# A change to a kernel

A Trainium2 kernel in raw Bass. Each change is traced through the code before it is run; then its result is given, and at the end why.

## The inputs

From the reference program:

~~~python
D_MODEL = 1024
BATCH = 1
SEQ = 128
DEPTH = 2
DEC_BATCH = 1
DEC_SEQ = 1024
PAST_LEN = 256
GRID_W = 64
N_EVEN = (DEPTH + 1) // 2
N_ODD = DEPTH // 2
MOD_CHUNKS = 6
EPS = 1e-6
CONV_DIM = D_MODEL // 2
CONV_W = 3
N_Q_HEADS = 8
N_KV_HEADS = 2
GQA_GROUP = N_Q_HEADS // N_KV_HEADS
HEAD_DIM = (D_MODEL // 2) // N_Q_HEADS
WINDOW = 128
ATTN_BLOCK = 128
ROPE_BASE = 10000.0
AB_IN = 3 * CONV_DIM + (N_Q_HEADS + 2 * N_KV_HEADS) * HEAD_DIM
AB_OUT = CONV_DIM + N_Q_HEADS * HEAD_DIM
GLA_HEADS = 4
GLA_DK = (D_MODEL // 2) // GLA_HEADS
GLA_DV = D_MODEL // GLA_HEADS
GLA_RANK = 16
GLA_GATE_NORM = 16.0
GLA_CHUNK = 64
GLA_IN = 2 * GLA_HEADS * GLA_DK + 2 * GLA_HEADS * GLA_DV + 2 * GLA_RANK
D_FF = 4 * D_MODEL
NEG_INF = -1e30
kernel_name = 'hybrid_diffusion_conv_swa_gla_step'
_drawn_inputs = setup_inputs
def setup_inputs(seed: int = 0) -> dict:
    key = jax.random.key(seed)
    ks = jax.random.split(key, 24)
    f32 = jnp.float32
    def nrm(k, shape, s):
        return jax.random.normal(k, shape, f32) * s
    return {
        'x_prompt': nrm(ks[0], (BATCH, SEQ, D_MODEL), 1.0),
        'x_sample': nrm(ks[1], (DEC_BATCH, DEC_SEQ, D_MODEL), 1.0),
        'cache_k': nrm(ks[2], (DEC_BATCH, N_EVEN, PAST_LEN, N_KV_HEADS, HEAD_DIM), 1.0),
        'cache_v': nrm(ks[3], (DEC_BATCH, N_EVEN, PAST_LEN, N_KV_HEADS, HEAD_DIM), 1.0),
        'state_fwd': nrm(ks[4], (DEC_BATCH, N_ODD, GLA_HEADS, GLA_DK, GLA_DV), 0.5),
        'state_bwd': nrm(ks[5], (DEC_BATCH, N_ODD, GLA_HEADS, GLA_DK, GLA_DV), 0.5),
        'c': nrm(ks[6], (DEC_BATCH, D_MODEL), 1.0),
        'c_ctx': nrm(ks[7], (D_MODEL,), 1.0),
        'mod_w': nrm(ks[8], (DEPTH, D_MODEL, MOD_CHUNKS * D_MODEL), D_MODEL ** -0.5),
        'mod_b': nrm(ks[9], (DEPTH, MOD_CHUNKS * D_MODEL), 0.02),
        'norm_g': 1.0 + nrm(ks[10], (DEPTH, 4, D_MODEL), 0.05),
        'ab_w_in': nrm(ks[11], (N_EVEN, D_MODEL, AB_IN), D_MODEL ** -0.5),
        'conv_w': nrm(ks[12], (N_EVEN, CONV_W, CONV_DIM), CONV_W ** -0.5),
        'attn_sink': nrm(ks[13], (N_EVEN, N_Q_HEADS), 1.0),
        'ab_w_out': nrm(ks[14], (N_EVEN, AB_OUT, D_MODEL), AB_OUT ** -0.5),
        'gla_w_in': nrm(ks[15], (N_ODD, D_MODEL, GLA_IN), D_MODEL ** -0.5),
        'gla_gate_w': nrm(ks[16], (N_ODD, 2, GLA_RANK, GLA_HEADS * GLA_DK), GLA_RANK ** -0.5),
        'gla_gate_b': nrm(ks[17], (N_ODD, 2, GLA_HEADS * GLA_DK), 0.1),
        'gla_norm_g': 1.0 + nrm(ks[18], (N_ODD, GLA_DV), 0.05),
        'gla_w_out': nrm(ks[19], (N_ODD, GLA_HEADS * GLA_DV, D_MODEL), (GLA_HEADS * GLA_DV) ** -0.5),
        'mlp_w1': nrm(ks[20], (DEPTH, D_MODEL, D_FF), D_MODEL ** -0.5),
        'mlp_w2': nrm(ks[21], (DEPTH, D_FF, D_MODEL), D_FF ** -0.5),
    }
def setup_inputs(seed=0):
    import zlib
    import numpy as np
    out = dict(_drawn_inputs(seed))
    spreads = {}
    factors = {'cache_k': 3.552,
     'cache_v': 3.131,
     'state_fwd': 25.86,
     'state_bwd': 29.274,
     'attn_sink': 8.0,
     'gla_norm_g': 8.595}
    for name, (base, spread) in spreads.items():
        noise = np.random.default_rng([zlib.crc32(name.encode()), seed]).standard_normal(out[name].shape)
        drawn = base * np.exp(spread * noise) if base else spread * noise
        out[name] = __import__('jax').numpy.asarray(drawn.astype(out[name].dtype))
    for name, factor in factors.items():
        out[name] = (out[name] * factor).astype(out[name].dtype)
    return out
~~~

## The kernel

This version passes the check below. Parts that the changes do not touch are left out, as marked.

~~~python
from contextlib import ExitStack, contextmanager
import numpy as np
import concourse.bass as bass
from concourse import mybir
ALU = mybir.AluOpType
ACT = mybir.ActivationFunctionType
F32 = mybir.dt.float32
F32R = mybir.dt.float32r
U8 = mybir.dt.uint8
AX_X = mybir.AxisListType.X
P = 128
D = 1024
DC = D // P
TILES = 9
# ... lines 15 to 17 left out
GN = GT * P
# ... lines 19 to 23 left out
HD = 64
# ... lines 25 to 28 left out
GH = 4
DV = 256
# ... lines 31 to 33 left out
GATE_NORM = 16.0
LEVELS = [64, 32, 16, 8, 4, 2, 1]
SLOTS = 4
# ... lines 37 to 46 left out
    def last(self, sem, lag=0):
# ... lines 48 to 51 left out
    def next(self, sem, n=1):
# ... lines 53 to 58 left out
        before = dict(self.n)
# ... lines 60 to 67 left out
def build(nc, io):
    base = 16512
    Q = TILES * D * 4
    RA, RB, RC, RD = (base + i * Q for i in range(4))
    RW = base + 4 * Q
    PANEL = D * 4
    RS = RW + 3 * SLOTS * PANEL
    RK = RS + 9248
    def at(name, shape, dt, offset):
        return nc.alloc_sbuf_tensor_at(name, shape, dt, offset=offset)
# ... lines 78 to 112 left out
    gq = at("gq", [P, TILES, GH, P], F32, RD)
    gk = at("gk", [P, TILES, GH, P], F32, RD + Q // 2)
# ... lines 115 to 146 left out
    st = [at(f"st{i}", [P, GH, DV], F32, w + 4096 * i) for i in range(2)]
    gap = [at(f"gap{i}", [P, 4, GH * P // 2], F32, o) for i, o in enumerate((w + 8192, w + 12288, w + 36864)[:3])]
    xx = [[at(f"xx{i}{x}", [P, GH, P], F32, w + 16384 + 4096 * i + 2048 * x) for x in range(2)] for i in range(2)]
    og = [at(f"og{i}", [P, D], F32, o) for i, o in enumerate((w + 45056, RS))]
# ... lines 151 to 153 left out
    att = [at(f"att{i}", [P, GH, P], F32, w + 32768 + 2048 * i) for i in range(2)]
    oo = [at(f"oo{i}", [P, D], F32, o) for i, o in enumerate((w + 36864, w + 32768))]
# ... lines 156 to 159 left out
    g_x = [at(f"g_x{i}", [P, TOK], F32, o) for i, o in enumerate((w + 32768, RA + 18432))]
    g_l = at("g_l", [P, TOK], F32, w + 37376)
# ... lines 162 to 167 stand in the diff
    rs4 = at("rs4", [P, TILES, 2, GH], F32, RK + 6304)
    k = RK
# ... lines 170 to 184 left out
    og_d = io["og_scratch"]
    with ExitStack() as ctx:
        ps = ctx.enter_context(nc.psum_tensor("ps", [P, 8, 512], F32))
        psf = ps[:, :, :].rearrange("p b n -> p (b n)")
        def sem(name):
            return ctx.enter_context(nc.semaphore(name))
# ... lines 191 to 259 left out
        og_out = [sem(f"og_out{i}") for i in range(2)]
        sp_gate = sem("sp_gate")
        og_in = [sem(f"og_in{i}") for i in range(2)]
# ... lines 263 to 272 left out
        d_ready = sem("d_ready")
        e_ready = sem("e_ready")
        xt_ready = sem("xt_ready")
        gram_ready = sem("gram_ready")
        gram_taken = sem("gram_taken")
        diag_ready = sem("diag_ready")
        khn_t = sem("khn_t")
        khn_ready = sem("khn_ready")
        ob_ready = sem("ob_ready")
        ob_taken = sem("ob_taken")
# ... lines 283 to 288 stand in the diff
        o_sq = sem("o_sq")
        o_rcp = sem("o_rcp")
        o_gate = sem("o_gate")
        o_nrm = sem("o_nrm")
        ot_ready = sem("ot_ready")
        gm_hi = sem("gm_hi")
# ... lines 295 to 300 stand in the diff
        ROUNDS = 2 * KINDS - 2
        LATE = ROUNDS * DC
# ... lines 303 to 311 left out
        MIXED = [(g, part) for g in range(GROUPS) for part in (1, 0)]
        MIX_CHUNKS = tuple(range(CC, DC)) + tuple(range(CC))
# ... lines 314 to 319 stand in the diff
            return [0] if b == 0 else [x for x in (b - 1, b, b + 1) if 1 <= x < TILES]
        def pair_of_unit(u):
# ... lines 322 to 383 left out
        def _(sp):
            T = Tally()
            sp.dma_start(rows3[0:DC, :], io["c_ctx"].rearrange("(r n) -> r n", n=P)).then_inc(cond_in, 16)
            sp.dma_start(rows3[DC:2 * DC, :], io["c"].rearrange("b (r n) -> (b r) n", n=P)).then_inc(cond_in, 16)
            sp.dma_start(ident[:], io["c_ident"]).then_inc(cond_in, 16)
            sp.sem_inc(pan_used, SLOTS - 1)
            fed = [0]
            def feed(pieces, slot=None):
# ... lines 392 to 394 left out
                sp.wait_ge(pan_used, T.next(pan_used))
                sp.sem_inc(sp_gate, 1)
                for lo, up, c0, c1, src in pieces:
                    dst = p_raw[s][lo:up, c0:c1] if c1 == DC else p_raw[s][lo:up, :, c0:c1]
                    sp.dma_start(dst, src).then_inc(pan_in[s], 16)
# ... lines 400 to 423 left out
            def late_mod(k):
                if k >= MODS:
                    sp.wait_ge(modp_used, FIRST_USED + k - MODS + 1)
# ... lines 427 to 429 left out
                sp.dma_start(mod_p[k % MODS][:], src).then_inc(modp_landed[k % MODS], 16)
            def first_mod(b):
                sp.dma_start(mod_w[b][:], io["mod_w"][0][P * b:P * (b + 1), 0:2 * D]).then_inc(mod_landed[b], 16)
            def first_x(n):
                if n == 0:
                    sp.dma_start(x_in[:, 0, :], io["x_prompt"][0]).then_inc(first_in[0], 16)
                    sp.dma_start(x_in[:, 1:3, :], io["x_sample"][0, 0:2 * P].rearrange("(t p) d -> p t d", p=P)).then_inc(
# ... lines 437 to 453 left out
            for dst, src in ((cosT[:], io["c_cos"]), (sinT[:], io["c_sin"]), (rot[:], io["c_rot"])):
                sp.dma_start(dst, src).then_inc(rope_in, 16)
            for dst, src in ((kc_n[:], io["cache_k"][0, 0].rearrange("(t p) h d -> p t (h d)", p=P)),
                             (v_c[:], io["cache_v"][0, 0].rearrange("(t p) h d -> p t (h d)", p=P)),
                             (band[:, 0, :], io["c_band"][:, 0, :]), (band[:, 2, :], io["c_band"][:, 1, :])):
                sp.dma_start(dst, src).then_inc(att_in, 16)
# ... lines 460 to 467 left out
            sp.wait_ge(modp_used, FIRST_USED + LATE)
            sp.sem_inc(pan_used, 1)
            feed(out_rows(0, out_chunk(0, 3)))
            def load_x(layer, n):
                if layer == 0:
                    if n == 0:
                        sp.dma_start(xt[0][:, 0, :], io["x_prompt"][0]).then_inc(x_loaded[0], 16)
                        sp.dma_start(xt[0][:, 1:3, :], io["x_sample"][0, 0:2 * P].rearrange("(t p) d -> p t d", p=P)).then_inc(
# ... lines 476 to 479 left out
                else:
                    sp.dma_start(xt[1][:, 3 * n:3 * n + 3, :], x_d[3 * n:3 * n + 3].rearrange("t p d -> p t d")).then_inc(
                        x_loaded[n], 16)
            def out_panels(layer, first):
                for p in range(first, OP_PANELS):
                    feed(out_rows(layer, out_chunk(layer, p)))
                    if p in (5, 9, 13):
                        if p == 5 and layer == 0:
                            sp.wait_ge(mix_lo, PIECES)
# ... lines 489 to 515 left out
                feed([(0, P, 0, DC, gla[P * c:P * (c + 1), part * D:(part + 1) * D].rearrange("p (c n) -> p c n", n=P))])
            sp.wait_ge(g_sum, 2 * GH)
# ... lines 518 to 523 stand in the diff
            sp.wait_ge(upd_ready, updates_done(2 * (TILES - 1)))
            feed(out_rows(1, 2))
            sp.wait_ge(o_ready, 2 * (TILES - 1))
            sp.wait_ge(st_out, 32)
            out_panels(1, 3)
            mlp_panels(1)
            for t in range(6, TILES):
# ... lines 531 to 540 stand in the diff
                for level in range(NL):
                    if LEVELS[level] > 1:
                        out.append(("S", tile, level))
                    out.append(("M", tile, level))
                    if level == 1 and a:
                        out += closing(TURNS[a - 1])
                    if level == 2 and tile != 1:
                        out.append(("k1", tile, 0))
                if tile:
                    out.append(("q1", tile, 0))
            return out + closing(TURNS[-1])
        factor_at = {x: i for i, x in enumerate(factor_order())}
# ... lines 553 to 567 stand in the diff
            return x[:, 0:2, :].rearrange("p u (h n) -> p (u h) n", n=P)
        def halves(t, level):
            return t.rearrange("p h (b s n) -> p (h b) s n", s=2, n=LEVELS[level])
        E_BANK = (2, 7)
        def factor(m):
            return ps[:, E_BANK[m % 2], :].rearrange("p (h n) -> p h n", h=GH)
        def by_parity(m, s):
            return m[:, :, :].rearrange("p (m s) n -> p m s n", s=2)[:, :, s, :]
        def turned_o(s):
            return psf[:, 0:2 * 512].rearrange("p (m s n) -> p m s n", s=2, n=P)[:, :, s, :]
        def pool_gla(pool):
# ... lines 579 to 587 stand in the diff
                    ref = tot_b[:, tile].unsqueeze(2) if kind == "q1" else b[:, tile, :, P - 1:P]
                    nc.gpsimd.tensor_tensor(plain(out), b[:, tile], ref.broadcast_to([P, GH, P]), ALU.subtract).then_inc(d_ready, 1)
                    continue
                n = LEVELS[level]
# ... lines 592 to 594 left out
                if n > 1:
                    f_ref, b_ref = (y.unsqueeze(3).broadcast_to(f.shape) for y in (f_ref, b_ref))
                    nc.gpsimd.tensor_tensor(x[:, :, 0::2], f, f_ref, ALU.subtract)
                    nc.gpsimd.tensor_tensor(x[:, :, 1::2], b_ref, b, ALU.subtract).then_inc(d_ready, 1)
# ... lines 599 to 604 stand in the diff
            for n in range(GROUPS):
                pool.wait_ge(x_new, TILES + 3 * n + 3)
# ... lines 607 to 610 left out
            for tile in range(TILES):
                if tile:
                    pool.wait_ge(o_sum, tile)
                pool.wait_ge(og_in[tile % 2], 16 * (tile // 2 + 1))
                if tile >= 2:
                    pool.wait_ge(ot_ready, tile - 1)
                nc.gpsimd.tensor_tensor(oo[tile % 2][:], o_b[tile][:], og[tile % 2][:], ALU.mult).then_inc(o_gate, 1)
# ... lines 618 to 620 left out
                nc.gpsimd.tensor_tensor(x, x, rs4[:, tile, 1, :].unsqueeze(2).broadcast_to([P, GH, DV]), ALU.mult).then_inc(o_nrm, 1)
# ... lines 622 to 632 left out
        def _(act):
# ... lines 634 to 650 left out
            def turn_take(bank, g, layer, kind, c, hi=None):
# ... lines 652 to 656 left out
                for out in ([h32[n % 2][:]] if hi is None else [h32[n % 2][:], hi]):
                    for lo, up, cond in conds(g):
                        last = nc.scalar.activation(out[:, lo * P:up * P], ps[:, bank, lo * P:up * P], ACT.Identity,
                                                    bias=mods[:, layer, kind, c, cond:cond + 1],
                                                    scale=mods[:, layer, kind + 1, c, cond:cond + 1])
                last.then_inc(tr_read, 1)
            def panel_split_hi(s, pieces=1, width=P):
                act.wait_ge(pan_in[s], T.next(pan_in[s], 16 * pieces))
                nc.scalar.activation(p_hi[s][:, :, 0:width], p_raw[s][:, :, 0:width], ACT.Copy).then_inc(pan_hi, 1)
# ... lines 666 to 674 left out
            def late_rows(q):
# ... lines 676 to 678 left out
                nc.scalar.activation(mod_r[:], ps[:, ROWS_BANK, 0:256], ACT.Copy).then_inc(mod_rows, 1)
            def unit_take(u):
                p, n = divmod(u, GROUPS)
                b = u % UNIT_BANKS
                cols = slice(GN * n, GN * (n + 1))
                src = ps[:, b, 0:GN]
                act.wait_ge(unit_done[b], u // UNIT_BANKS + 1)
                if p < 6:
                    dst = k_t[:, cols] if p == 0 else v_t[:, cols] if p == 1 else q_t[:, p - 2, cols]
                    nc.scalar.activation(dst, src, ACT.Copy, scale=1.0 if p < 2 else HD ** -0.5).then_inc(unit_read[b], 1)
                    return
                i, part = divmod(p - 6, 3)
                if part == 1:
# ... lines 692 to 695 left out
                    if n == 0:
                        nc.scalar.activation(u_cv[:, 1:P + 1], ps[:, b, 0:P], ACT.Copy)
                        nc.scalar.activation(u_cv[:, P + 3:GN + 3], ps[:, b, P:GN], ACT.Copy).then_inc(unit_read[b], 1)
                    else:
                        nc.scalar.activation(u_cv[:, GN * n + 3:GN * (n + 1) + 3], src, ACT.Copy).then_inc(unit_read[b], 1)
# ... lines 701 to 744 left out
            def mixed_hi(i):
                g, part = MIXED[i]
                cols = slice(GN * g, GN * (g + 1))
# ... lines 748 to 907 left out
            def qk_take(p, n):
                if p == 0:
# ... lines 910 to 912 left out
                    nc.scalar.activation(r_t[:, GN * n:GN * (n + 1)], ps[0:3 * ZR, b, 0:GN], ACT.Copy).then_inc(r_hi, 1)
                    T.add(part_read[b])
                else:
                    dst, scale = (gq, P ** -0.5) if p < 5 else (gk, 1.0)
# ... lines 917 to 942 left out
            def v_take(g):
                for t in range(GT):
                    act.wait_ge(acc_done[t], T.next(acc_done[t]))
                    nc.scalar.activation(gv[:, 3 * g + t, :], acc(t), ACT.Copy).then_inc(acc_read[t], 1)
                    T.add(acc_read[t])
            def og_take(g):
                for t in range(GT):
# ... lines 950 to 952 left out
                    if i >= 2:
                        act.wait_ge(og_out[i % 2], 16 * (i // 2))
                    nc.scalar.activation(og_s[i % 2][:], acc(t), ACT.Silu).then_inc(acc_read[t], 1)
                    act.wait_ge(acc_read[t], T.next(acc_read[t]))
                    act.dma_start(og_d[3 * g + t], og_s[i % 2][:]).then_inc(og_out[i % 2], 16)
# ... lines 958 to 965 left out
            def z_exp(i):
                act.wait_ge(g_neg, i + 1)
                nc.scalar.activation(g_l[:], g_l[:], ACT.Exp).then_inc(act_own, 1)
# ... lines 969 to 978 left out
            for q in range(2 * OP_PANELS):
# ... lines 980 to 983 left out
                if q == Z_FIRST - 4:
                    act.wait_ge(gla_in, 96)
                    for d in range(2):
                        nc.scalar.activation(gw_h[d][2 * ZR:3 * ZR, :], gw[d][2 * ZR:3 * ZR, :], ACT.Copy)
                        nc.scalar.activation(gw_r[d][0:2 * ZR, :], gw[d][0:2 * ZR, :], ACT.Copy).then_inc(gw_hi, 1)
# ... lines 989 to 999 left out
            def decays():
                act.wait_ge(g_sum, 2 * GH)
                nc.scalar.activation(dec[:, 0:TILES, :], bc_f[:, :, :, P - 1], ACT.Exp, scale=1 / GATE_NORM)
                nc.scalar.activation(dec[:, TILES:2 * TILES, :], tot_b[:], ACT.Exp, scale=1 / GATE_NORM).then_inc(dec_ready, 1)
            def exp_factor(kind, tile, level=0):
                m = factor_at[(kind, tile, level)]
                if m >= 2:
                    act.wait_ge(xt_ready, m - 1)
                else:
                    act.wait_ge(acc_read[(0, GT - 1)[m]], values_taken[(0, GT - 1)[m]])
                s = 1 / GATE_NORM
# ... lines 1011 to 1017 stand in the diff
                else:
                    r = gap_at[("g", tile, level)]
                    act.wait_ge(d_ready, r + 1)
                    n = LEVELS[level]
                    x = gap_of(r)[:, 0::3, :] if kind == "S" else gap_of(r)[:, 1:3, :]
# ... lines 1023 to 1028 stand in the diff
                turns[0] += 1
                act.wait_ge(khn_t, n + 1)
                if n >= 2:
                    act.wait_ge(upd_ready, updates_done(n - 1))
                nc.scalar.activation(khn[n % 2][:].rearrange("p h n -> p (h n)"), ps[:, bank, :], ACT.Copy).then_inc(khn_ready, 1)
            def o_take(a):
                act.wait_ge(ob_ready, a + 1)
                nc.scalar.activation(o_b[TURNS[a]][:], psf[:, 3 * 512:5 * 512], ACT.Copy).then_inc(ob_taken, 1)
            for a, tile in enumerate(TURNS):
                for level in range(NL):
                    if LEVELS[level] > 1:
                        exp_factor("S", tile, level)
                    exp_factor("M", tile, level)
                    if level == 0:
                        if a >= 2:
                            act.wait_ge(ob_ready, a - 1)
                        act.wait_ge(gram_ready, 8 * a + 1)
                        nc.scalar.activation(att[a % 2][:].rearrange("p h n -> p (h n)"), ps[:, 0, :], ACT.Copy,
                                             scale=2.0).then_inc(diag_ready, 1)
                    if level == 0 and a:
                        turn_take_k(3)
# ... lines 1050 to 1057 stand in the diff
                        act.wait_ge(st_ready, 1)
                        act.dma_start(io["new_state_bwd"][0, 0].rearrange("h k v -> k h v"), st[0][:]).then_inc(st_out, 16)
                    if level == 6 and a:
# ... lines 1061 to 1072 stand in the diff
                act.dma_start(og[tile % 2][:], og_d[tile]).then_inc(og_in[tile % 2], 16)
            def head_norm(tile):
                if tile:
                    act.wait_ge(o_sum, tile)
                for h in range(GH):
                    last = nc.scalar.activation(junk_n[:, h * DV:(h + 1) * DV], o_b[tile][:, h * DV:(h + 1) * DV], ACT.Square,
                                                accum_out=rs4[:, tile, 0, h:h + 1])
                own(last)
                nc.scalar.activation(rs4[:, tile, 1, :], rs4[:, tile, 0, :], ACT.Sqrt, bias=eps[:, 0:1],
                                     scale=1.0 / DV).then_inc(o_sq, 1)
            def gated_hi(tile):
                act.wait_ge(ot_ready, tile + 1)
# ... lines 1085 to 1096 stand in the diff
                head_norm(tile)
                if tile + 2 < TILES - 1:
                    turn_take_k((2, 7)[tile % 2])
                if tile and tile + 1 < TILES:
# ... lines 1101 to 1108 stand in the diff
            for t in range(GT):
                post_square(1, 1, 2, t)
            act.wait_ge(cache_out, 32)
            act.wait_ge(st_out, 32)
        @block.vector
        def _(dve):
# ... lines 1115 to 1128 left out
            def first_scale(g):
                for t in range(GT):
# ... lines 1131 to 1134 left out
                    V.tensor_scalar(x_in[:, i, :], x_in[:, i, :], r, None, ALU.mult).then_inc(xn_ready, 1)
# ... lines 1136 to 1177 left out
            def rope(r):
                x, cols = rope_piece(r)
# ... lines 1180 to 1182 left out
                V.tensor_tensor(rt2[:], ps[:, ROPE_BANK, :], sinT[:, cols], ALU.mult).then_inc(rope_read, 1)
# ... lines 1184 to 1187 left out
            def conv(u):
                i, part, n = (u - CONV_UNIT) // 9, (u - CONV_UNIT) // 3 % 3, u % GROUPS
                cols = slice(GN * n, GN * (n + 1))
                w = [vec2[:, 74 + CC * a + i:75 + CC * a + i] for a in range(3)]
                if part == 1:
# ... lines 1193 to 1197 left out
                    if n == 2:
# ... lines 1199 to 1202 left out
                        V.scalar_tensor_tensor(out=y_cv[:], in0=u_cv[:, 2:1156], scalar=w[2], in1=y_cv[:],
                                               op0=ALU.mult, op1=ALU.add).then_inc(conv_y, 1)
# ... lines 1205 to 1213 left out
            def maxima(p):
# ... lines 1215 to 1217 left out
                for u in range(2):
                    last = None
                    for i, tile in enumerate(own_tiles(b)):
                        if b and tile != b:
                            cols = s_bank(u)[:, (i + 2) * P:(i + 3) * P]
# ... lines 1223 to 1237 left out
            def mixed_lo(i):
                g, part = MIXED[i]
                cols = slice(GN * g, GN * (g + 1))
# ... lines 1241 to 1375 left out
            def r_lo(n):
                b = (0, 1, 8)[n] % PARTS
                cols = slice(GN * n, GN * (n + 1))
# ... lines 1379 to 1399 left out
            def z_neg(i):
# ... lines 1401 to 1403 left out
                V.scalar_tensor_tensor(out=g_l[:], in0=x, scalar=-1.0, in1=x, op0=ALU.mult, op1=ALU.min).then_inc(g_neg, 1)
# ... lines 1405 to 1440 left out
            dve.wait_ge(g_sum, 2 * GH)
            dve.wait_ge(acc_done[GT - 1], ACC_AFTER_GLA_IN)
            def scale(kind, tile, level=0):
                m = factor_at[(kind, tile, level)]
                a = TURNS.index(tile)
                dve.wait_ge(e_ready, m + 1)
                if kind in ("S", "M"):
                    if kind == "S" or LEVELS[level] == 1:
                        reader = 8 * a + 1 + level - 2 if level >= 2 else 8 * a - 1 - (level == 1)
                        if reader > 0:
                            dve.wait_ge(gram_ready, reader + 1)
                    out, x = xx[level % 2][0 if kind == "S" else 1][:], (gk if kind == "S" else gq)[:, tile]
                elif kind == "k1":
                    if a:
                        dve.wait_ge(khn_t, a)
                    out, x = kh[:], gk[:, tile]
                elif kind == "q1":
                    if a > 1:
                        dve.wait_ge(ob_ready, a)
# ... lines 1460 to 1474 stand in the diff
            def state_step(d, tile):
                dve.wait_ge(upd_ready, steps_done[0] + 1)
                if tile == 0:
                    V.tensor_copy(st[0][:].rearrange("p h v -> p (h v)"), psf[:, 5 * 512:7 * 512]).then_inc(st_ready, 1)
                else:
                    for h in range(GH):
                        last = V.scalar_tensor_tensor(out=st[1][:, h, :], in0=st[1][:, h, :],
                                                      scalar=dec[:, TILES * d + tile, h:h + 1],
                                                      in1=psf[:, 5 * 512 + DV * h:5 * 512 + DV * (h + 1)],
                                                      op0=ALU.mult, op1=ALU.add)
# ... lines 1485 to 1487 left out
            for a, tile in enumerate(TURNS):
                for level in range(NL):
# ... lines 1490 to 1498 stand in the diff
                            scale(*x)
                    if level == 2 and tile != 1:
                        scale("k1", tile)
                if a:
# ... lines 1503 to 1505 left out
                    if a == 2:
                        dve.wait_ge(st_in, 16)
                    state_step(1, TURNS[a - 1])
                if tile:
                    scale("q1", tile)
# ... lines 1511 to 1516 left out
            def forward_step(tile, pair):
                n = 2 * tile + pair
                dve.wait_ge(upd_ready, TILES - 1 + n + 1)
                if tile:
                    dve.wait_ge(o_ready, n - 1)
# ... lines 1522 to 1534 stand in the diff
            def gated_lo(tile):
                dve.wait_ge(gm_hi, tile + 1)
                for s in range(2):
                    last = V.scalar_tensor_tensor(out=by_parity(m_lo[tile], s), in0=turned_o(s), scalar=vec2[:, 72 + s:73 + s],
                                                  in1=by_parity(m_hi[tile], s).bitcast(F32), op0=ALU.mult, op1=ALU.subtract)
                last.then_inc(gm_lo, 1)
            dve.wait_ge(ob_taken, TILES)
            dve.wait_ge(st_out, 16)
            for tile in range(TILES):
# ... lines 1544 to 1550 stand in the diff
                    dve.wait_ge(o_ready, 2 * tile)
                    V.tensor_tensor(o_b[tile][:], psf[:, 3 * 512:5 * 512], o_b[tile][:], ALU.add).then_inc(o_sum, 1)
# ... lines 1553 to 1559 stand in the diff
            out_stage(1)
            mlp(1)
# ... lines 1562 to 1564 left out
        def _(pe):
            T = Tally()
            M = nc.tensor
# ... lines 1568 to 1628 left out
            def scores(p):
# ... lines 1630 to 1642 left out
                for c0, first, m in runs:
                    for u in range(2):
                        rows = slice(HD * u, HD * (u + 1))
# ... lines 1646 to 1657 left out
            def output(p):
# ... lines 1659 to 1665 left out
                for i, (what, x) in enumerate(values):
                    for u in range(2):
                        cols = slice(HD * u, HD * (u + 1))
# ... lines 1669 to 1751 left out
            def rows_panel(s, lhs, begin, end, slots=(0, 1, 2), order=(0, 1, 2), before=None):
                for t in order:
# ... lines 1754 to 1761 left out
                    for x, w, edge in ((x_hi, p_hi, 0), (x_hi, p_lo, 1), (x_lo, p_hi, 2)):
                        for half in range(2):
                            cols = slice(512 * half, 512 * (half + 1))
# ... lines 1765 to 1946 left out
            def forward_update(tile, pair):
# ... lines 1948 to 1951 left out
                for h in range(2 * pair, 2 * pair + 2):
                    last = M.matmul(psf[:, 5 * 512 + DV * h:5 * 512 + DV * (h + 1)], khn[n % 2][:, h, :],
                                    gv[:, tile, DV * h:DV * (h + 1)], start=True, stop=True)
# ... lines 1955 to 1972 stand in the diff
                    pe.wait_ge(khn_ready, min(a + 1, TILES - 1))
                    if a == 1:
                        pe.wait_ge(st_in, 16)
                    if a >= 2:
                        pe.wait_ge(st_ready, a)
                for h in range(h0, h1):
                    o = psf[:, 3 * 512 + DV * h:3 * 512 + DV * (h + 1)]
                    last = M.matmul(o, att[a % 2][:, h, :], gv[:, tile, DV * h:DV * (h + 1)], start=True, stop=(tile == 0))
                    if tile:
                        last = M.matmul(o, qh[:, h, :], st[1][:, h, :], start=False, stop=True)
                if h1 == GH:
                    last.then_inc(ob_ready, 1)
            for a, tile in enumerate(TURNS):
                gram(a, 0, gk[:, tile], gq[:, tile])
                for level in range(NL):
                    pe.wait_ge(xt_ready, factor_at[("M", tile, level)] + 1)
# ... lines 1989 to 1992 left out
                    if 2 <= level < 6 and a:
                        att_out(a - 1, level - 2, level - 1)
                    if level == 6 and tile != 1:
                        pe.wait_ge(xt_ready, factor_at[("k1", tile, 0)] + 1)
                        if a:
                            pe.wait_ge(ob_taken, a)
                        else:
# ... lines 2000 to 2008 stand in the diff
                    pe.wait_ge(khn_ready, TILES - 1 + tile - 1)
                turn_k(gk[:, tile], (2, 7)[tile % 2])
            def from_state(tile, pair):
# ... lines 2012 to 2023 stand in the diff
                pe.wait_ge(o_nrm, tile + 1)
# ... lines 2025 to 2036 stand in the diff
                        from_state(tile, pair)
                    if tile < TILES - 1:
# ... lines 2039 to 2074 left out
def kernel(**inputs):
# ... lines 2076 to 2080 left out
    io = {name: nc.dram_tensor(name, a.shape, mybir.dt.from_np(a.dtype), kind="ExternalInput").ap()
          for name, a in arrays.items()}
    for name, shape in _OUTS:
        io[name] = nc.dram_tensor(name, shape, F32, kind="ExternalOutput").ap()
    for name in ("x_scratch", "og_scratch"):
        io[name] = nc.dram_tensor(name, (TILES, P, D), F32, kind="Internal").ap()
# ... lines 2087 to 2089 left out
~~~

## The check

Each version is built for the chip and then run in the instruction-level simulator with its race detector on. The run must end, and the outputs must be finite and agree with the reference within bounds. A version can fail by a data race, a semaphore race, a deadlock, NaN or inf, wrong values, a read of memory that it has not written, or a refusal by the build. The simulator fills memory that was never written with NaN and refuses most reads of bytes that still belong to an earlier tile. The race detector takes semaphore waits and drains, with what follows from them, as order. Queue order serves between TensorE's matmuls and transposes, except in the row-tile case below; on another engine it does not order a compute instruction's write after an earlier compute instruction's read, whatever the distance. It also counts as data races, when nothing orders them, two engines on one PSUM bank and 32-partition quadrant, reads included; two matmuls from different row tiles of one tiling mode into one bank and quadrant; and two Pool instructions in which different Q7 cores both read or both write the same 16 partitions, the cores being counted from each operand's start partition. A wait on an engine's compute instruction covers its earlier compute instructions. Most reads of SBUF or PSUM bytes last written under another tensor's name are refused, padding included.

## Change 1, to the kernel above

~~~diff
--- before.py
+++ after.py
@@ -162,6 +162,7 @@
     gw = [at(f"gw{i}", [3 * ZR, GH * P], F32, o) for i, o in enumerate((w + 41984, RK + 3104))]
     gw_r = [at(f"gw_r{i}", [3 * ZR, GH * P], F32R, o) for i, o in enumerate((w + 41984, RK + 3104))]
     gw_h = [at(f"gw_h{i}", [3 * ZR, GH * P], F32R, w + 37376 + 2048 * i) for i in range(2)]
+    ek = at("ek", [P, GH, P], F32, RS + 4608)
     masks = at("masks", [P, len(LEVELS), P], F32, RS)
     tot_b = at("tot_b", [P, TILES, GH], F32, RS + 8704)
     dec = at("dec", [P, 2 * TILES, GH], F32, RS + 8864)
@@ -283,6 +284,7 @@
         upd_ready = sem("upd_ready")
         st_ready = sem("st_ready")
         st_in = sem("st_in")
+        stf_in = sem("stf_in")
         st_out = sem("st_out")
         o_ready = sem("o_ready")
         o_sum = sem("o_sum")
@@ -295,6 +297,9 @@
         gm_lo = sem("gm_lo")
         dec_ready = sem("dec_ready")
         gla_free = sem("gla_free")
+        wide_placed = sem("wide_placed")
+        ek_ready = sem("ek_ready")
+        k0_ready = sem("k0_ready")
         block = ctx.enter_context(nc.Block())
         N_CONST = 6
         O_BANK, TURN_BANK, ROWS_BANK, ROPE_BANK, KC_BANK = 3, 3, 2, 7, 5
@@ -314,6 +319,10 @@
         OUT_SLOTS = ((0, 1, 2), (3, 0, 1), (2, 0, 1))
         OUT_ORDER = ((0, 1, 2), (1, 2, 0), (1, 2, 0))
         OUT_USES = [sum(s.count(i) for s in OUT_SLOTS) for i in range(GT + 1)]
+        TURNS = [0] + list(range(TILES - 1, 0, -1))
+        NL = len(LEVELS)
+        WIDE = 1
+        FINE = NL - WIDE
         def updates_done(n):
             return n if n < TILES else TILES - 1 + 2 * (n - TILES + 1)
         def own_tiles(b):
@@ -518,6 +527,13 @@
             sp.dma_start(masks[:], io["c_masks"]).then_inc(mask_in, 16)
             sp.wait_ge(acc_done[GT - 1], ACC_AFTER_GLA_IN)
             sp.dma_start(st[1][:], io["state_bwd"][0, 0].rearrange("h k v -> k h v")).then_inc(st_in, 16)
+            sp.wait_ge(st_out, 16)
+            sp.dma_start(st[0][:], io["state_fwd"][0, 0].rearrange("h k v -> k h v")).then_inc(stf_in, 16)
+            for i in range(2):
+                sp.wait_ge(og_out[i], 16 * ((TILES + 1 - i) // 2))
+            sp.dma_start(og[0][:], og_d[0]).then_inc(og_in[0], 16)
+            sp.wait_ge(gram_taken, FINE * TILES)
+            sp.dma_start(og[1][:], og_d[1]).then_inc(og_in[1], 16)
             sp.wait_ge(gla_free, 1)
             feed(out_rows(1, 0))
             feed(out_rows(1, 1))
@@ -531,10 +547,10 @@
                 sp.wait_ge(x_new, 27 + t + 1)
                 sp.dma_start(io["y_sample"][0, P * (t - 1):P * t], xt[1][:, t, :]).then_inc(y_last, 16)
             sp.wait_ge(y_last, 48)
-        TURNS = [0] + list(range(TILES - 1, 0, -1))
-        NL = len(LEVELS)
         def closing(tile):
-            return ([("k0", tile, 0)] if tile < TILES - 1 else []) + ([("q0", tile, 0)] if tile else [])
+            return [("q0", tile, 0)] if tile else []
+        def key_order():
+            return [tile for tile in TURNS if tile < TILES - 1]
         def factor_order():
             out = []
             for a, tile in enumerate(TURNS):
@@ -553,15 +569,20 @@
         FACTORS = len(factor_at)
         def gap_order():
             out = []
-            for kind, tile, level in factor_order():
-                if kind == "M":
+            for a, tile in enumerate(TURNS):
+                for level in range(NL):
                     out.append(("g", tile, level))
-                elif kind in ("k0", "q1"):
-                    out.append((kind, tile, 0))
+                    if level == 1 and a and TURNS[a - 1] in key_order():
+                        out.append(("k0", TURNS[a - 1], 0))
+                if tile:
+                    out.append(("q1", tile, 0))
+            out.append(("k0", TURNS[-1], 0))
             return out
         gap_at = {x: i for i, x in enumerate(gap_order())}
         def gap_user(kind, tile, level):
-            return factor_at[("M" if kind == "g" else kind, tile, level)]
+            if kind == "k0":
+                return ek_ready, key_order().index(tile) + 1
+            return e_ready, factor_at[("M" if kind == "g" else kind, tile, level)] + 1
         def gap_of(r):
             return gap[r % len(gap)]
         def plain(x):
@@ -579,9 +600,16 @@
             pool.wait_ge(g_sum, 2 * GH)
             pool.wait_ge(pan_used, SLOTS + FEEDS_TO_GLA - 2)
             gaps = gap_order()
+            def scale_keys(tile):
+                n = key_order().index(tile)
+                pool.wait_ge(ek_ready, n + 1)
+                pool.wait_ge(gram_ready, 8 * (TURNS.index(tile) + 1))
+                nc.gpsimd.tensor_tensor(gk[:, tile], gk[:, tile], ek[:], ALU.mult).then_inc(k0_ready, 1)
             for r, (kind, tile, level) in enumerate(gaps):
+                if kind == "g" and level == 4 and TURNS.index(tile) and TURNS[TURNS.index(tile) - 1] in key_order():
+                    scale_keys(TURNS[TURNS.index(tile) - 1])
                 if r >= len(gap):
-                    pool.wait_ge(e_ready, gap_user(*gaps[r - len(gap)]) + 1)
+                    pool.wait_ge(*gap_user(*gaps[r - len(gap)]))
                 out = gap_of(r)
                 if kind in ("k0", "q1"):
                     b = bc_b if kind == "q1" else bc_f
@@ -599,6 +627,7 @@
                 else:
                     nc.gpsimd.tensor_tensor(x[:, :, 1, :], b_ref, b[:, :, 0, :], ALU.subtract)
                     nc.gpsimd.tensor_tensor(x[:, :, 2, :], f[:, :, 1, :], f_ref, ALU.subtract).then_inc(d_ready, 1)
+            scale_keys(TURNS[-1])
         @block.gpsimd
         def _(pool):
             T = Tally()
@@ -1011,7 +1040,7 @@
                 out = factor(m)
                 if kind in ("k1", "q0"):
                     nc.scalar.activation(out, (bc_b if kind == "k1" else bc_f)[:, tile], ACT.Exp, scale=s).then_inc(e_ready, 1)
-                elif kind in ("q1", "k0"):
+                elif kind == "q1":
                     r = gap_at[(kind, tile, 0)]
                     act.wait_ge(d_ready, r + 1)
                     nc.scalar.activation(out, plain(gap_of(r)), ACT.Exp, scale=-s).then_inc(e_ready, 1)
@@ -1023,6 +1052,25 @@
                     y = out.rearrange("p h (b s n) -> p s (h b) n", s=2, n=n)
                     nc.scalar.activation(y, x.rearrange("p s (b n) -> p s b n", n=n), ACT.Exp,
                                          scale=-s if kind == "S" else s).then_inc(e_ready, 1)
+            def exp_keys(tile):
+                n, r = key_order().index(tile), gap_at[("k0", tile, 0)]
+                if n == 0:
+                    for i in range(2):
+                        act.wait_ge(og_out[i], 16 * ((TILES + 1 - i) // 2))
+                else:
+                    act.wait_ge(k0_ready, n)
+                act.wait_ge(d_ready, r + 1)
+                nc.scalar.activation(ek[:], plain(gap_of(r)), ACT.Exp, scale=-1 / GATE_NORM).then_inc(ek_ready, 1)
+            def place_wide(a, level):
+                n = LEVELS[level]
+                bank = (8 * a + 1 + level) % 2
+                act.wait_ge(gram_ready, 8 * a + 2 + level)
+                act.wait_ge(diag_ready, a + 1)
+                x = ps[:, bank, :].rearrange("p (h n) -> p h n", h=GH)
+                for b in range(P // n):
+                    rows, c = slice(n * b, n * (b + 1)), n * (b + 1 - 2 * (b % 2))
+                    last = nc.scalar.activation(att[a % 2][rows, :, c:c + n], x[rows, :, c:c + n], ACT.Copy)
+                last.then_inc(wide_placed, 1)
             turns = [0]
             def turn_take_k(bank):
                 n = turns[0]
@@ -1050,8 +1098,12 @@
                     if level == 1 and a:
                         for x in closing(TURNS[a - 1]):
                             exp_factor(*x)
+                        if TURNS[a - 1] in key_order():
+                            exp_keys(TURNS[a - 1])
                     if level == 2 and tile != 1:
                         exp_factor("k1", tile)
+                    if 1 <= level <= WIDE:
+                        place_wide(a, level - 1)
                     if level == 3 and a == 0:
                         decays()
                     if level == 2 and a == 2:
@@ -1061,12 +1113,14 @@
                         o_take(a - 1)
                 if tile:
                     exp_factor("q1", tile)
+            exp_keys(TURNS[-1])
             for x in closing(TURNS[-1]):
                 exp_factor(*x)
-            o_take(TILES - 1)
             act.wait_ge(xt_ready, FACTORS)
             act.sem_inc(gla_free, 1)
-            act.dma_start(st[1][:], io["state_fwd"][0, 0].rearrange("h k v -> k h v")).then_inc(st_in, 16)
+            turn_take_k(2)
+            turn_take_k(7)
+            o_take(TILES - 1)
             def load_og(tile):
                 if tile >= 2:
                     act.wait_ge(o_gate, tile - 1)
@@ -1085,12 +1139,6 @@
                 for s in range(2):
                     last = nc.scalar.activation(by_parity(m_hi[tile], s), turned_o(s), ACT.Copy, scale=vec2[:, 72 + s:73 + s])
                 last.then_inc(gm_hi, 1)
-            for i in range(2):
-                act.wait_ge(og_out[i], 16 * ((TILES + 1 - i) // 2))
-            load_og(0)
-            load_og(1)
-            turn_take_k(2)
-            turn_take_k(7)
             for tile in range(TILES):
                 if tile >= 2:
                     gated_hi(tile - 2)
@@ -1101,8 +1149,8 @@
                     load_og(tile + 1)
                 if tile == 1:
                     act.wait_ge(st_ready, TILES - 1 + 2)
-                    act.dma_start(io["new_state_fwd"][0, 0].rearrange("h k v -> k h v"), st[0][:]).then_inc(st_out, 16)
-                if tile >= TILES - 2:
+                    act.dma_start(io["new_state_fwd"][0, 0].rearrange("h k v -> k h v"), st[1][:]).then_inc(st_out, 16)
+                if tile < 2:
                     panel_hi()
             out_stage(1)
             mlp(1)
@@ -1460,15 +1508,15 @@
                     out, x = qh[:], gq[:, tile]
                 else:
                     dve.wait_ge(gram_ready, 8 * (a + 1))
-                    out = x = (gk if kind == "k0" else gq)[:, tile]
+                    out = x = gq[:, tile]
                 V.tensor_tensor(out, x, factor(m), ALU.mult).then_inc(xt_ready, 1)
             def place(a, level):
                 dve.wait_ge(gram_ready, 8 * a + 2 + level)
-                if level == 0:
-                    dve.wait_ge(diag_ready, a + 1)
+                if level == WIDE:
+                    dve.wait_ge(wide_placed, WIDE * (a + 1))
                     dve.wait_ge(mask_in, 16)
                 else:
-                    dve.wait_ge(gram_taken, NL * a + level)
+                    dve.wait_ge(gram_taken, FINE * a + level - WIDE)
                 V.copy_predicated(att[a % 2][:], masks[:, level, :].bitcast(mybir.dt.int32).unsqueeze(1).broadcast_to([P, GH, P]),
                                   ps[:, (8 * a + 1 + level) % 2, :].rearrange("p (h n) -> p h n", h=GH)).then_inc(gram_taken, 1)
             steps_done = [0]
@@ -1490,9 +1538,9 @@
                     if LEVELS[level] > 1:
                         scale("S", tile, level)
                     scale("M", tile, level)
-                    if level:
+                    if level > WIDE:
                         place(a, level - 1)
-                    elif a:
+                    elif level == 0 and a:
                         place(a - 1, NL - 1)
                     if level == 1 and a:
                         for x in closing(TURNS[a - 1]):
@@ -1522,13 +1570,13 @@
                 heads = range(2 * pair, 2 * pair + 2)
                 if tile == 0:
                     cols = slice(2 * DV * pair, 2 * DV * (pair + 1))
-                    V.tensor_copy(st[0][:].rearrange("p h v -> p (h v)")[:, cols],
+                    V.tensor_copy(st[1][:].rearrange("p h v -> p (h v)")[:, cols],
                                   psf[:, 5 * 512 + 2 * DV * pair:5 * 512 + 2 * DV * (pair + 1)]).then_inc(st_ready, 1)
                     return
                 if tile > 1:
                     dve.wait_ge(st_ready, TILES - 1 + n - 1)
                 for h in heads:
-                    last = V.scalar_tensor_tensor(out=st[1][:, h, :], in0=st[1][:, h, :], scalar=dec[:, tile, h:h + 1],
+                    last = V.scalar_tensor_tensor(out=st[0][:, h, :], in0=st[0][:, h, :], scalar=dec[:, tile, h:h + 1],
                                                   in1=psf[:, 5 * 512 + DV * h:5 * 512 + DV * (h + 1)],
                                                   op0=ALU.mult, op1=ALU.add)
                 last.then_inc(st_ready, 1)
@@ -1544,7 +1592,7 @@
                 if tile >= 3:
                     gated_lo(tile - 3)
                 if tile == 1:
-                    dve.wait_ge(st_in, 32)
+                    dve.wait_ge(stf_in, 16)
                 if tile < TILES - 1:
                     forward_step(tile, 0)
                 if tile:
@@ -1553,7 +1601,7 @@
                     root_inverse(tile - 1)
                 if tile < TILES - 1:
                     forward_step(tile, 1)
-                if tile >= TILES - 2:
+                if 1 <= tile <= 2:
                     panel_lo()
             gated_lo(TILES - 3)
             root_inverse(TILES - 1)
@@ -1955,18 +2003,20 @@
                 last.then_inc(upd_ready, 1)
             def gram(a, i, stationary, moving):
                 if i < 2 and a:
-                    pe.wait_ge(gram_taken, NL * a - 1 + i)
+                    pe.wait_ge(gram_taken, FINE * a - 1 + i)
                 elif i == 2:
                     pe.wait_ge(diag_ready, a + 1)
+                elif 2 < i < 3 + WIDE:
+                    pe.wait_ge(wide_placed, WIDE * a + i - 2)
                 elif i > 2:
-                    pe.wait_ge(gram_taken, NL * a + i - 2)
+                    pe.wait_ge(gram_taken, FINE * a + i - 2 - WIDE)
                 for h in range(GH):
                     last = M.matmul(ps[:, i % 2, h * P:(h + 1) * P], stationary[:, h, :], moving[:, h, :], start=True, stop=True)
                 last.then_inc(gram_ready, 1)
             def att_out(a, h0, h1):
                 tile = TURNS[a]
                 if h0 == 0:
-                    pe.wait_ge(gram_taken, NL * (a + 1))
+                    pe.wait_ge(gram_taken, FINE * (a + 1))
                     if a:
                         pe.wait_ge(ob_taken, a)
                         pe.wait_ge(xt_ready, factor_at[("q1", tile, 0)] + 1)
@@ -2000,9 +2050,8 @@
                             for t in range(GT):
                                 pe.wait_ge(acc_read[t], acc_uses[t])
                         turn_k(kh, 3)
-            att_out(TILES - 1, 0, GH)
             def turn_k0(tile):
-                pe.wait_ge(xt_ready, factor_at[("k0", tile, 0)] + 1)
+                pe.wait_ge(k0_ready, key_order().index(tile) + 1)
                 if tile == 0:
                     pe.wait_ge(xt_ready, FACTORS)
                 if tile >= 2:
@@ -2012,12 +2061,12 @@
                 pe.wait_ge(xt_ready, factor_at[("q0", tile, 0)] + 1)
                 if tile == 1:
                     pe.wait_ge(ob_taken, TILES)
-                    pe.wait_ge(st_in, 32)
+                    pe.wait_ge(stf_in, 16)
                 else:
                     pe.wait_ge(o_sum, tile - 1)
                     pe.wait_ge(st_ready, TILES - 1 + 2 * (tile - 1) + pair + 1)
                 for h in range(2 * pair, 2 * pair + 2):
-                    last = M.matmul(psf[:, 3 * 512 + DV * h:3 * 512 + DV * (h + 1)], gq[:, tile, h, :], st[1][:, h, :],
+                    last = M.matmul(psf[:, 3 * 512 + DV * h:3 * 512 + DV * (h + 1)], gq[:, tile, h, :], st[0][:, h, :],
                                     start=True, stop=True)
                 last.then_inc(o_ready, 1)
             def turn_o(tile):
@@ -2025,12 +2074,14 @@
                 if tile:
                     pe.wait_ge(gm_lo, tile)
                 else:
-                    pe.wait_ge(gram_taken, NL * TILES)
+                    pe.wait_ge(gram_taken, FINE * TILES)
                 for c in range(DC):
                     last = turn(psf[:, c * P:(c + 1) * P], oo[tile % 2][:, c * P:(c + 1) * P])
                 last.then_inc(ot_ready, 1)
+            att_out(TILES - 1, 0, 2)
             turn_k0(0)
             turn_k0(1)
+            att_out(TILES - 1, 2, GH)
             for tile in range(TILES):
                 for pair in range(2):
                     if tile:
~~~

### Trace

1. The diff, in order.
- `ek` [P,GH,P] F32 (2048 B) is added at RS+4608; new semaphores are `stf_in`, `wide_placed`, `ek_ready`, `k0_ready`.
- `TURNS`, `NL` move up; `WIDE`=1, `FINE`=6.
- SP now loads `st[0]` (state_fwd), `og[0]` and `og[1]`.
- `closing` loses k0; `gap_order` is rewritten; `gap_user` returns a pair.
- Pool gains `scale_keys`, ACT gains `exp_keys` and `place_wide`.
- `gla_free` comes before the last `o_take`; the khn takes move before it; ACT's first og loads go.
- `st` roles swap in the forward pass; the new-state DMA reads `st[1]`.
- Panel splits move to early tiles (ACT 0-1, DVE 1-2).
- PE: `gram`, `att_out`, `turn_k0`, `from_state`, `turn_o` waits change; the last `att_out` is split.

2. Gram banks and counts. `gram(a,i)` writes bank i%2. `place_wide(a,0)` reads bank (8a+1)%2=1 after gram_ready 8a+2, which is i=1. i=3 rewrites bank 1 after wide_placed a+1. i=4 waits gram_taken 6a+1, the place(a,1) that read i=2. i=7 waits 6a+4, place(a,4), reader of i=5. Next turn, i=0 waits 6a-1 (place 5, bank 0) and i=1 waits 6a (place 6, bank 1). DVE places levels 1..5 in-loop and level 6 at the next level 0, six per turn, so FINE=6 agrees; the last tile's place sits in unprinted lines. No two engines meet on a bank.

3. Does `place_wide` copy the right blocks? n=64: b=0 gives rows 0-63, c=64; b=1 gives rows 64-127, c=0. Those are the two off-diagonal halves, which the level-64 split (one half forward, the other backward) needs. Partition starts 0 and 64 are plain; PSUM to SBUF on ScalarE is legal. The ACT diagonal write to `att` is ordered by `act.wait_ge(diag_ready, a + 1)`, and DVE's first merge by wide_placed a+1. The mask contents are built outside the printed text.

4. Gap ring. Per later turn: g0, g1, (k0), g2...g6, q1. ACT's order is S0 M0, S1 M1, q0, k0, S2..., so d_ready r+1 agrees. Total 63+8+8=79 gaps; the last, k0 of tile 1, is r=78, slot 0. Its reuse waits for r=75, g5 of tile 1, through e_ready. A later slot after a k0 waits ek_ready index+1. No early overwrite.

5. Keys. key_order = 0,7,6,...,1. exp_keys(0) runs at a=1; exp_keys(7) at a=3 needs k0_ready 1, made by Pool before g4 of a=1. exp_keys(1) needs 7, made before g4 of a=8. scale_keys(7) waits ek_ready 2 and gram_ready 24. Cycle? Besides the earlier `k0_ready` or `og_out`, ACT's ek needs only gap k0, which Pool issues before g4, so none. The `gk` overwrite against DVE reads for S and k1: gram i=7 waited for xt_ready of M6, later than both, and Pool waits gram_ready 8(a+1). Closed transitively.

6. `ek` bytes: RS+4608..6656. Masks end at RS+3584, `og[1]` at RS+4096, `tot_b` begins at RS+8704. An og staging buffer may lie there; exp_keys(0) waits both og_out totals, 80 and 64. If `junk_n` lies there, its first write follows the second `turn_take_k`, hence turn_k0(1), hence k0_ready 8. The other tenants' addresses are unprinted.

7. xt_ready no longer counts k0, and `factor_at` dropped it too; ACT, DVE and PE all use `factor_at`, so bank parity 2/7 keeps. turn_k0(0) waits FACTORS before writing bank 2.

8. Tail deadlock? ACT: exp_keys(1), q0(1), xt_ready FACTORS, take khn(2), khn(7), o_take(8). PE: att_out(8,0,2) needs gram_taken 54, ob_taken 8 (o_take(7) at level 6 of a=8), khn_ready 8, all earlier; then turn_k0(0), turn_k0(1), att_out(8,2,4). ACT's takes n=8 and 9 need upd_ready 7 and 8, the backward updates. It advances. Banks 2/7 against 3/4 do not meet.

9. States. SP writes `st[0]` after st_out 16, when the backward output DMA is done reading. Can the second st_out increment meet that wait? It follows st_ready 10, and DVE waited st_out 16 before those steps, so the first is always ahead. DVE writes `st[1]` at tile 0 after ob_taken 9, past att_out(8)'s reads. Tile 1 reads and updates `st[0]` behind `stf_in` 16; DVE's update waits o_ready. The output DMA of `st[1]` waits st_ready 10 and nothing rewrites it before st_out 32.

10. og loads. `og[0]` (w+45056..49152) waits both og_out sums, covering DRAM and staging. `og[1]` overlaps the masks; SP waits gram_taken 54, the last mask read. Pool's oo[0] (w+36864) overlaps gap 2, and the old late load no longer delays it. Last gap-2 use is q1, r=77; ACT read it before exp_keys(1), and Pool has waited ek_ready 8. That also covers o_take(0), the writer of `o_b[0]`. oo[1] overlaps `att`; tile 1 waits o_sum 1, behind ob_taken 9. load_og(2) begins at ACT tile 1, after o_gate 1: the counts are right.

11. Removed cover: gla_free used to follow o_take(8), so SP's feeds came after att_out(8) had read `att[0]` and `qh`. Now only xt_ready FACTORS stands before it (SP itself adds gram_taken 54). Does the raw slot of out_rows(1,0) or (1,1) lie on those bytes? Free by then are gaps 0 and 1 (last reads on ACT before gla_free) and `xx` (gram_ready 72 before q0's scale). The panel addresses and `qh` are unprinted, so this remains open. `panel_hi` itself runs after o_take(8), so the hi copies are behind att_out; whether they or the DVE lo copies meet `khn` or `oo` also depends on the unprinted layout.

12. `turn_o(0)` writes banks 0/1 after gram_taken 54, which lies behind wide_placed 9. No conflict.

13. Weighing: every printed count, bank and ordering closes, with no certain fault. The riskiest new access with printed bytes is Pool's early oo[0] over gap 2, closed by `pool.wait_ge(ek_ready, n + 1)` in the last scale_keys. The residual risk is a race from the earlier gla_free and panel splits against unprinted addresses. The forecast is a pass.

Verdict before the run: it passes the check (chance of passing: 70 in 100).

### Result

The version passed the check. It also gave the right result on a Trainium2 chip.

## Why change 1 passed

A near version failed with a semaphore race:

~~~text
SemaphoreRace: SP (I-1254) increments semaphore 236:st_in from 16 to 32 and is not ordered after PE (I-18432)'s wait for it >= 16, which can be met by SP (I-1252) (incremented it to 16) and also by this update: on hardware the wait may pass after either.
~~~

From that version to this one:

~~~diff
--- before.py
+++ after.py
@@ -285,4 +285,5 @@
         st_ready = sem("st_ready")
         st_in = sem("st_in")
+        stf_in = sem("stf_in")
         st_out = sem("st_out")
         o_ready = sem("o_ready")
@@ -528,5 +529,5 @@
             sp.dma_start(st[1][:], io["state_bwd"][0, 0].rearrange("h k v -> k h v")).then_inc(st_in, 16)
             sp.wait_ge(st_out, 16)
-            sp.dma_start(st[0][:], io["state_fwd"][0, 0].rearrange("h k v -> k h v")).then_inc(st_in, 16)
+            sp.dma_start(st[0][:], io["state_fwd"][0, 0].rearrange("h k v -> k h v")).then_inc(stf_in, 16)
             for i in range(2):
                 sp.wait_ge(og_out[i], 16 * ((TILES + 1 - i) // 2))
@@ -1592,5 +1593,5 @@
                     gated_lo(tile - 3)
                 if tile == 1:
-                    dve.wait_ge(st_in, 32)
+                    dve.wait_ge(stf_in, 16)
                 if tile < TILES - 1:
                     forward_step(tile, 0)
@@ -2061,5 +2062,5 @@
                 if tile == 1:
                     pe.wait_ge(ob_taken, TILES)
-                    pe.wait_ge(st_in, 32)
+                    pe.wait_ge(stf_in, 16)
                 else:
                     pe.wait_ge(o_sum, tile - 1)
~~~

The weak place is the early forward-state load, now issued by SP after only `sp.wait_ge(st_out, 16)`. That output follows `st_ready` 1, the copy of tile 0's state into `st[0]`. PE's `pe.wait_ge(st_in, 16)` stands in `att_out` for `a == 1`, issued at level 2 of turn 2, and nothing printed puts it, or the first load's increment of `st_in`, before `st_out` 16. In the near version the load also raised `st_in`, so the first wait could be met by either load.

The message shows exactly this: SP I-1254 takes `st_in` from 16 to 32, unordered after PE I-18432's wait, likely the one in `att_out`. Here that load has its own `stf_in`. `st_in` then rises only once, and DVE's and PE's tile-1 waits name `stf_in` 16.

The kernel before the change did share `st_in`, but ACT issued the second load after `o_take(TILES - 1)` and `xt_ready` at `FACTORS`, both behind the first waits.

The rule behind the message: a wait must not be open to an increment that is ordered neither after the wait nor after the increments that the wait counts. The DMA skill page adds that two DMAs in flight on one semaphore can fill each other's count. The near version on a chip: not run.

The trace in hindsight. The forecast was right. Step 9 came nearest to the decisive point: it placed `st[0]`'s load behind `st_out` 16, its users behind `stf_in` 16, and tested the two `st_out` increments against each other. It never asked why `stf_in` is apart from `st_in`, nor compared SP's load with PE's `st_in` wait in `att_out`, so the riskiest ordering stayed unexamined. Step 13 named `oo[0]` over gap 2 instead.

Recounts hold: 79 gaps, `gram_taken` 54, `gram_ready` 72, `og_out` 80 and 64. Step 3's mask contents, step 6's other tenants and `junk_n`, and step 11's panel and `qh` addresses rested on left-out lines; the pass settles those doubts for the simulator, and the chip run gave right results.

To carry over. When a DMA is moved earlier and shares a semaphore with an earlier load, check that its increment is ordered after every engine's wait for the lower count, or after the earlier load's increment; the wait that guards its buffer need not give either order.
